# Three-layer forward pass with convolution, differential attention, feed-forward and gated mixing blocks

A Trainium2 kernel in Tile, and a series of changes to it. Each change is traced through the code, then its result is given.

The kernel keeps 256 tokens as two token tiles `h[0]` and `h[1]` in SBUF and streams most weight matrices through `make_next`, which loads a `raw` tile and splits it into a rounded `whi` part and a `wlo` remainder. `stage` multiplies `uth`/`utl` (or `ath`/`atl`, `yth`/`ytl`) by those units with three matmuls per product in `mm3`, alternating the token tiles in cuts of at most `lead` units, and calls `done(t, accs[t])` when a token tile is complete. `done` evacuates PSUM on ScalarE or VectorE, updates the residual or an activation, and in some stages transposes the result on TensorE through `ptile()` for the next stage. Slots of the tags `whi`, `wlo`, `raw`, `t2`, `t4`, `acc` and `pt` rotate. The scheduler orders all accesses by the dependencies it records while the code is traced, and a tile waits for its slot at its first write.

## The inputs

The reference program's inputs, by name, type and shape:

~~~text
x: float32 [1, 256, 1024]
p: float32 [2, 1, 256, 256]
conv_norm_g: float32 [1, 1024]
conv_w_pw1: float32 [1, 1024, 2048]
conv_b_pw1: float32 [1, 2048]
conv_dw_w: float32 [1, 31, 1024]
conv_dw_b: float32 [1, 1024]
conv_ln_g: float32 [1, 1024]
conv_ln_b: float32 [1, 1024]
conv_w_pw2: float32 [1, 1024, 1024]
conv_b_pw2: float32 [1, 1024]
attn_norm_g: float32 [1, 1024]
attn_w_qkv: float32 [1, 1024, 3072]
attn_q_norm_g: float32 [1, 64]
attn_k_norm_g: float32 [1, 64]
attn_lambda_q1: float32 [1, 64]
attn_lambda_k1: float32 [1, 64]
attn_lambda_q2: float32 [1, 64]
attn_lambda_k2: float32 [1, 64]
attn_sub_norm_g: float32 [1, 128]
attn_w_o: float32 [1, 1024, 1024]
rel_bias: float32 [32, 8]
ffn_norm_g: float32 [2, 1024]
ffn_w_gate: float32 [2, 1024, 2816]
ffn_w_up: float32 [2, 1024, 2816]
ffn_w_down: float32 [2, 2816, 1024]
ple_norm_g: float32 [2, 1024]
ple_w_gate: float32 [2, 1024, 1024]
ple_w_proj: float32 [2, 256, 1024]
norm_g_2: float32 [1, 1024]
w_in_2: float32 [1, 1024, 12288]
sgu_ln_g_2: float32 [1, 1024]
sgu_ln_b_2: float32 [1, 1024]
sgu_w_2: float32 [1, 8, 128, 128]
sgu_b_2: float32 [1, 8, 128]
pool_w_2: float32 [1, 4, 256, 256]
pool_b_2: float32 [1, 1024]
pool_scale_2: float32 [1, 1024]
conv_w_2: float32 [1, 3, 1024]
conv_b_2: float32 [1, 1024]
w_branch_a_2: float32 [1, 1024, 1024]
w_branch_b_2: float32 [1, 1024, 1024]
w_branch_c_2: float32 [1, 1024, 1024]
w_out_2: float32 [1, 1024, 1024]
final_g_2: float32 [1024]
~~~

## The kernel

This version passes the check below.

~~~python
import math
from contextlib import ExitStack
import numpy as np
import concourse.bass as bass
import concourse.tile as tile
from concourse import mybir
from concourse._compat import with_exitstack
from concourse.masks import make_identity
F32 = mybir.dt.float32
F32R = mybir.dt.float32r
AF = mybir.ActivationFunctionType
ALU = mybir.AluOpType
AX = mybir.AxisListType
P = 128
D = 1024
S = 256
NT = S // P
KD = D // P
DFF = 2816
KF = DFF // P
TAPS = 31
HEADS = 8
HD = 64
NB = 32
EPS = 1e-6
LN_EPS = 1e-5
NEG = -1.0e30
LAMBDA_INIT = 0.8 - 0.6 * math.exp(-0.3 * 1)
WINDOWS = (2, 4, 8, 16)
RW = 384
CONV_DVE = (0, 2, 6, 7)
CONV_POOL = (1, 3)
CONV_PE = (4, 5)
LOOKAHEAD = 4
LEAD = 5
WARM = 16
FILL = 4
def t5_buckets(dist):
    n = np.maximum(dist, 0)
    nf = np.maximum(n, 1).astype(np.float32)
    large = 16 + (
        np.log(nf / np.float32(16)) / np.float32(math.log(128 / 16)) * np.float32(16)
    ).astype(np.int32)
    return np.where(n < 16, n, np.minimum(large, NB - 1))
def shape_constants():
    i = np.arange(RW)
    dist = 255 - i
    hot = np.zeros((NB + 1, RW), np.float32)
    ok = dist >= 0
    hot[t5_buckets(dist)[ok], i[ok]] = 1.0
    hot[NB, ~ok] = 1.0
    s = np.arange(S)
    band = np.zeros((P, 4, 384), np.float32)
    for k, w in enumerate(WINDOWS):
        m = ((s[None, :] <= s[:, None]) & (s[None, :] > s[:, None] - w)).astype(np.float32)
        m /= np.minimum(s + 1, w).astype(np.float32)[:, None]
        m -= np.eye(S, dtype=np.float32)
        band[:, k, :S] = m[:, :P].T
        band[:, k, S:] = m[P:, P:].T
    return hot, band.reshape(P, 4 * 384)
@with_exitstack
def model_kernel(ctx: ExitStack, tc: tile.TileContext, I: dict, hot, band, out):
    nc = tc.nc
    PS = bass.MemoryType.PSUM
    def pool(name, bufs=1, **kw):
        return ctx.enter_context(tc.tile_pool(name=name, bufs=bufs, **kw))
    const = pool("const")
    p_raw = pool("raw", 4)
    p_hi = pool("whi", 8)
    p_lo = pool("wlo", 8)
    p_act = pool("act")
    p_bc = pool("bc", 2)
    p_t4 = pool("t4", 6)
    p_t2 = pool("t2", 4)
    p_sm = pool("sm", 4)
    p_acc = pool("acc", 2, space=PS)
    p_pt = pool("pt", 4, space=PS)
    p_dram = pool("dram", 1, space=bass.MemoryType.DRAM)
    n_tiles = [0]
    def nm(s):
        n_tiles[0] += 1
        return f"{s}_{n_tiles[0]}"
    def t4(shape=(P, D), dt=F32):
        return p_t4.tile(list(shape), dt, tag="t4", name=nm("t4"))
    def t2(shape=(P, 512), dt=F32):
        return p_t2.tile(list(shape), dt, tag="t2", name=nm("t2"))
    def sm(n, dt=F32):
        return p_sm.tile([P, n], dt, tag=f"sm{n}", name=nm("sm"))
    def acc():
        return p_acc.tile([P, D], F32, tag="acc", name=nm("acc"))
    def ptile():
        return p_pt.tile([P, 512], F32, tag="pt", name=nm("pt"))
    zero = const.tile([P, P], F32, name="zero")
    nc.vector.memset(zero, 0.0)
    pt = ptile()
    for _ in range(WARM):
        nc.tensor.matmul(pt[:, :P], zero, zero, start=True, stop=True)
    sig = sm(1)
    nc.scalar.activation(sig, zero[:, :1], AF.Sigmoid)
    ident = const.tile([P, P], F32, name="ident")
    make_identity(nc, ident)
    mhalf = const.tile([P, 16], F32, name="mhalf")
    nc.gpsimd.memset(mhalf, -0.5)
    def bc(src):
        t = p_bc.tile([P, D], F32, tag="bc", name=nm("bc"))
        nc.sync.dma_start(t, src.partition_broadcast(P))
        return t
    def split(dst_hi, dst_lo, src):
        nc.scalar.activation(dst_hi, src, AF.Copy)
        nc.vector.tensor_tensor(out=dst_lo, in0=src, in1=dst_hi.bitcast(F32), op=ALU.subtract)
    def split_scaled(dst_hi, dst_lo, src, f):
        nc.scalar.activation(dst_hi, src, AF.Copy, scale=f)
        nc.vector.scalar_tensor_tensor(out=dst_lo, in0=src, scalar=f, in1=dst_hi.bitcast(F32), op0=ALU.mult, op1=ALU.subtract)
    stream = []
    units = {}
    n_sub = [0]
    def add_unit(key, parts, width=1024):
        stream.append((key, parts, width))
    made = [0]
    rounding = {}
    def make_next():
        key, parts, width = stream[made[0]]
        made[0] += 1
        raw = p_raw.tile([P, 1024], F32, tag="raw", name=nm("raw"))
        for dst, src in parts:
            nc.sync.dma_start(dst(raw), src)
        hi = p_hi.tile([P, 1024], F32R, tag="whi", name=nm("whi"))
        lo = p_lo.tile([P, 1024], F32R, tag="wlo", name=nm("wlo"))
        rounding[key] = nc.scalar.activation(hi[:, :width], raw[:, :width], AF.Copy).ins
        for c in range(0, width, 512):
            s = slice(c, min(width, c + 512))
            eng = nc.gpsimd if n_sub[0] % 5 in (1, 3) else nc.vector
            n_sub[0] += 1
            eng.tensor_tensor(out=lo[:, s], in0=raw[:, s], in1=hi[:, s].bitcast(F32), op=ALU.subtract)
        units[key] = (hi, lo)
    order = {}
    def need(key):
        if not order:
            order.update((u[0], i) for i, u in enumerate(stream))
        while made[0] < min(len(stream), order[key] + 1 + LOOKAHEAD):
            make_next()
        return units[key]
    def add_full(key, w, nk=KD):
        for u in range(nk):
            add_unit((key, u), [(lambda raw: raw, w[u * P:(u + 1) * P, :])])
    def add_pair(key, wa, wb, c, n, kper):
        for u in range(KD // kper):
            add_unit((key, u), [
                (
                    lambda raw, h=h: raw.rearrange("p (k h n) -> p k h n", k=kper, h=2)[:, :, h, :],
                    w[u * kper * P:(u + 1) * kper * P, c:c + n].rearrange("(k p) n -> p k n", p=P),
                )
                for h, w in enumerate((wa, wb))
            ])
    w1 = I["conv_w_pw1"][0]
    for g in range(4):
        add_pair(("pw1", g), w1[:, :D], w1[:, D:], g * 256, 256, 2)
    add_full("pp0", I["ple_w_proj"][0], 2)
    add_full("pw2", I["conv_w_pw2"][0])
    def add_ffn(i):
        wg, wu = I["ffn_w_gate"][i], I["ffn_w_up"][i]
        for g in range(5):
            add_pair((f"gu{i}", g), wg, wu, g * 512, 512, 1)
        add_pair((f"gu{i}", 5), wg, wu, 2560, 256, 2)
        add_full(f"down{i}", I["ffn_w_down"][i], KF)
        add_full(f"ple{i}", I["ple_w_gate"][i])
    add_ffn(0)
    wqkv = I["attn_w_qkv"][0]
    for c in range(2):
        add_pair(("qk", c), wqkv[:, :D], wqkv[:, D:2 * D], c * 512, 512, 1)
    add_full("v", wqkv[:, 2 * D:])
    add_full("pp1", I["ple_w_proj"][1], 2)
    add_full("wo", I["attn_w_o"][0])
    add_ffn(1)
    win = I["w_in_2"][0]
    def add_win(j):
        add_full(("in", j), win[:, j * D:(j + 1) * D])
    for j in (1, 0, 2, 3, 4):
        add_win(j)
    for c in range(2):
        add_unit(("band", c), [(lambda raw: raw[:, :768], band[:, c * 768:(c + 1) * 768])], 768)
    add_win(5)
    for k in range(2):
        add_unit(("poolw", k), [(
            lambda raw: raw.rearrange("p (g n) -> p g n", g=4),
            I["pool_w_2"][0][:, k * P:(k + 1) * P, :].rearrange("g p n -> p g n"),
        )])
    for j in (7, 8, 6, 9):
        add_win(j)
    add_full("bra", I["w_branch_a_2"][0])
    add_win(10)
    add_full("brb", I["w_branch_b_2"][0])
    add_win(11)
    add_full("brc", I["w_branch_c_2"][0])
    add_full("wout", I["w_out_2"][0])
    def mm3(accs, lh, ll, wh, wl, start, stop):
        n = len(accs)
        for b in range(n):
            nc.tensor.matmul(accs[b], lh, wh[b], start=start, stop=False)
        for b in range(n):
            nc.tensor.matmul(accs[b], lh, wl[b], start=False, stop=False)
        for b in range(n):
            nc.tensor.matmul(accs[b], ll, wh[b], start=False, stop=stop)
    def stage(keys, lhs, done, kper=1, nb=2, lead=LEAD):
        accs = [acc(), acc()]
        n = len(keys)
        nk = n * kper
        cuts = list(range(n, 0, -lead))[::-1]
        lo_u = 0
        for cut in cuts:
            us = range(lo_u, cut)
            lo_u = cut
            for t in range(NT):
                for u in us:
                    wh, wl = (w.rearrange("p (k b n) -> p k b n", k=kper, b=nb) for w in need(keys[u]))
                    for k in range(kper):
                        kt = u * kper + k
                        lh, ll = lhs(t, kt)
                        mm3(
                            [accs[t][:, b * 512:(b + 1) * 512] for b in range(nb)], lh, ll,
                            [wh[:, k, b] for b in range(nb)], [wl[:, k, b] for b in range(nb)],
                            kt == 0, kt == nk - 1,
                        )
                if cut == n:
                    done(t, accs[t])
    uth = p_act.tile([P, KD, S], F32R, name="uth")
    utl = p_act.tile([P, KD, S], F32R, name="utl")
    def ut(t, kt):
        return uth[:, kt, t * P:(t + 1) * P], utl[:, kt, t * P:(t + 1) * P]
    def transposed(src, n, dst):
        for b0 in range(0, n, 4):
            m = min(4, n - b0)
            pt = ptile()
            for b in range(m):
                nc.tensor.transpose(pt[:, b * P:(b + 1) * P], src[:, (b0 + b) * P:(b0 + b + 1) * P], ident)
            dst(b0, m, pt[:, :m * P].rearrange("p (b n) -> p b n", b=m))
    def into(hi, lo, t, k0=0):
        def put(b0, m, pt):
            s = (slice(None), slice(k0 + b0, k0 + b0 + m), slice(t * P, (t + 1) * P))
            split(hi[s], lo[s], pt)
        return put
    def rstd_of(ssq, n, scale, eps, post=None):
        r = sm(n)
        nc.gpsimd.tensor_scalar(out=r, in0=ssq, scalar1=scale, scalar2=eps, op0=ALU.mult, op1=ALU.add)
        r2 = sm(n)
        nc.gpsimd.tensor_tensor(out=r2, in0=r, in1=mhalf[:, :n], op=ALU.pow)
        if post is not None:
            nc.gpsimd.tensor_scalar(out=r2, in0=r2, scalar1=post, scalar2=0.0, op0=ALU.mult, op1=ALU.add)
        return r2
    def norm_stat(x):
        junk = t4()
        ssq = sm(1)
        nc.scalar.activation(junk, x, AF.Square, accum_out=ssq)
        return rstd_of(ssq, 1, 1.0 / D, EPS)
    rstd = [None, None]
    def norm_ut(t, g):
        for c in range(2):
            s = slice(c * 512, (c + 1) * 512)
            u = t2()
            nc.vector.tensor_tensor(out=u, in0=h[t][:, s], in1=g[:, s], op=ALU.mult)
            transposed(u, 4, into(uth, utl, t, 4 * c))
        rstd[t] = norm_stat(h[t])
    h = []
    for t in range(NT):
        ht = p_act.tile([P, D], F32, name=f"h{t}")
        nc.sync.dma_start(ht, I["x"][0, t * P:(t + 1) * P, :])
        h.append(ht)
    g_conv = bc(I["conv_norm_g"][0])
    at = {}
    prt = const.tile([P, 96], F32, name="prt")
    def blocks(v):
        return v.rearrange("(j c) -> j c", c=P)
    def params(base, items):
        prow = t4((P, P))
        r0 = 0
        for name, src in items:
            n = src.shape[0]
            if src.shape[1] == HD:
                for c in range(2):
                    nc.sync.dma_start(prow[r0:r0 + n, c * HD:(c + 1) * HD], src)
            else:
                nc.sync.dma_start(prow[r0:r0 + n, :], src)
            at[name] = base + r0
            r0 += n
        pt = ptile()
        nc.tensor.transpose(pt[:, :r0], prow[:r0, :], ident[:r0, :r0])
        nc.vector.tensor_copy(prt[:, base:base + r0], pt[:, :r0])
        return base + r0
    def pcol(name, j=0):
        return prt[:, at[name] + j:at[name] + j + 1]
    base = params(0, [("b1", blocks(I["conv_b_pw1"][0])), ("dwb", blocks(I["conv_dw_b"][0]))])
    dww = t4((124, 2, P))
    nc.sync.dma_start(dww, I["conv_dw_w"][0].rearrange("k (j c) -> (k j) c", c=P).rearrange("(a r) c -> r a c", a=2))
    wdw = const.tile([P, 2, 124], F32, name="wdw")
    pt = ptile()
    for a in range(2):
        nc.tensor.transpose(pt[:, a * 124:(a + 1) * 124], dww[:, a, :], ident[:124, :124])
    nc.vector.tensor_copy(wdw, pt[:, :248].rearrange("p (a r) -> p a r", a=2))
    wdwf = wdw.rearrange("p a r -> p (a r)")
    rs = [norm_stat(h[t]) for t in range(NT)]
    for c in range(2):
        for t in range(NT):
            s = slice(c * 512, (c + 1) * 512)
            u = t2()
            nc.vector.scalar_tensor_tensor(
                out=u, in0=h[t][:, s], scalar=rs[t], in1=g_conv[:, s], op0=ALU.mult, op1=ALU.mult
            )
            transposed(u, 4, into(uth, utl, t, 4 * c))
    cbuf = p_act.tile([P, 2, KD, 288], F32, tag="bigA", name="cbuf")
    ubuf, cout = cbuf[:, 0], cbuf[:, 1]
    nc.gpsimd.memset(ubuf[:, :, 0:30], 0.0)
    def tap(k, j):
        return wdwf[:, k * KD + j:k * KD + j + 1]
    n_fill = [0]
    def filler():
        u = 3 + n_fill[0] // FILL
        n_fill[0] += 1
        return tc.issue_after(rounding[("pw1", min(u, 15) // 4), min(u, 15) % 4])
    def conv_dve(j, s0=0, n=S):
        o = cout[:, j, s0:s0 + n]
        for k in range(TAPS):
            src = ubuf[:, j, s0 + k:s0 + k + n]
            if k == 0:
                nc.vector.tensor_scalar(out=o, in0=src, scalar1=tap(k, j), scalar2=pcol("dwb", j), op0=ALU.mult, op1=ALU.add)
            else:
                nc.vector.scalar_tensor_tensor(out=o, in0=src, scalar=tap(k, j), in1=o, op0=ALU.mult, op1=ALU.add)
            yield
    prods = p_act.tile([P, 6, 4, S], F32, tag="bigB", name="prods")
    def conv_pool(j):
        tot = None
        for i, k0 in enumerate(range(0, TAPS, 4)):
            n = min(4, TAPS - k0)
            pr = prods[:, 3 * CONV_POOL.index(j) + (1 + i % 2 if i else 0)]
            for k in range(n):
                kw = dict(bias=pcol("dwb", j)) if k0 + k == 0 else {}
                with filler():
                    nc.scalar.activation(
                        pr[:, k, :], ubuf[:, j, k0 + k:k0 + k + S], AF.Identity if kw else AF.Copy, scale=tap(k0 + k, j), **kw
                    )
            if tot is None:
                tot = pr
            else:
                for k in range(0, n, 2):
                    s = slice(k, min(n, k + 2))
                    nc.gpsimd.tensor_tensor(out=tot[:, s, :], in0=tot[:, s, :], in1=pr[:, s, :], op=ALU.add)
        nc.gpsimd.tensor_tensor(out=tot[:, :2, :], in0=tot[:, :2, :], in1=tot[:, 2:, :], op=ALU.add)
        nc.gpsimd.tensor_tensor(out=cout[:, j, :S], in0=tot[:, 0, :], in1=tot[:, 1, :], op=ALU.add)
    def diags(j):
        out = []
        for k0 in range(0, TAPS, 8):
            n = min(8, TAPS - k0)
            dg = t4((P, 8, P))
            if j % 2:
                w = wdwf.rearrange("p (k j) -> p k j", j=KD)[:, k0:k0 + n, j]
                nc.gpsimd.tensor_tensor(
                    out=dg[:, :n, :], in0=ident.unsqueeze(1).to_broadcast([P, n, P]),
                    in1=w.unsqueeze(2).to_broadcast([P, n, P]), op=ALU.mult,
                )
            else:
                for k in range(n):
                    with filler():
                        nc.scalar.activation(dg[:, k, :], ident, AF.Copy, scale=tap(k0 + k, j))
            out += [dg[:, k, :] for k in range(n)]
        return out
    def conv_pe(j):
        cp = ptile()
        for k, dg in enumerate(diags(j)):
            last = nc.tensor.matmul(cp[:, :S], dg, ubuf[:, j, k:k + S], start=k == 0, stop=k == TAPS - 1)
        nc.scalar.activation(cout[:, j, :S], cp[:, :S], AF.Identity, bias=pcol("dwb", j))
        return last.ins
    def run(*gens):
        gens = list(gens)
        while gens:
            gens = [g for g in gens if next(g, 0) is None]
    for g in range(4):
        outs = []
        if g == 0:
            for jj in range(2):
                a = acc()
                outs += [(jj, half, a[:, half * 512:half * 512 + S]) for half in range(2)]
        else:
            for jj in range(2):
                a = ptile()
                outs += [(jj, half, a[:, half * S:(half + 1) * S]) for half in range(2)]
        for kts, os in [(range(2 * u, 2 * u + 2), outs) for u in range(4)] if g == 0 else [(range(KD), [o]) for o in outs]:
            for jj, half, o in os:
                c = half * 256 + jj * P
                for kt in kts:
                    wh, wl = (w[:, (kt % 2) * 512 + c:(kt % 2) * 512 + c + P] for w in need((("pw1", g), kt // 2)))
                    nc.tensor.matmul(o, wh, uth[:, kt, :], start=kt == 0, stop=False)
                    nc.tensor.matmul(o, wh, utl[:, kt, :], start=False, stop=False)
                    nc.tensor.matmul(o, wl, uth[:, kt, :], start=False, stop=kt == KD - 1)
        for jj in range(2):
            j = 2 * g + jj
            (_, _, ua), (_, _, ug) = outs[2 * jj:2 * jj + 2]
            sg = t2((P, S))
            nc.scalar.activation(sg, ug, AF.Sigmoid, bias=pcol("b1", KD + j))
            nc.vector.scalar_tensor_tensor(
                out=ubuf[:, j, 30:30 + S], in0=ua, scalar=pcol("b1", j), in1=sg, op0=ALU.add, op1=ALU.mult
            )
    for j in CONV_PE:
        last_conv = conv_pe(j)
    for j in CONV_POOL:
        conv_pool(j)
    for a, b in zip(CONV_DVE[::2], CONV_DVE[1::2]):
        run(conv_dve(a), conv_dve(b))
    if len(CONV_DVE) % 2:
        run(conv_dve(CONV_DVE[-1]))
    def ple_proj(i):
        pth = t2((P, 2, S), F32R)
        ptl = t2((P, 2, S), F32R)
        for t in range(NT):
            px = t2((P, 256))
            nc.sync.dma_start(px, I["p"][i, 0, t * P:(t + 1) * P, :])
            transposed(px, 2, into(pth, ptl, t))
        w = [need((f"pp{i}", k)) for k in range(2)]
        dst = p_act.tile([P, NT, D], F32, tag="m8", name=f"pproj{i}")
        for t in range(NT):
            for b in range(2):
                pt = ptile()
                s = slice(b * 512, (b + 1) * 512)
                for k in range(2):
                    ts = slice(t * P, (t + 1) * P)
                    mm3([pt], pth[:, k, ts], ptl[:, k, ts], [w[k][0][:, s]], [w[k][1][:, s]], k == 0, k == 1)
                nc.scalar.activation(dst[:, t, s], pt, AF.Copy)
        return dst
    pproj = ple_proj(0)
    g_ln = bc(I["conv_ln_g"][0])
    b_ln = bc(I["conv_ln_b"][0])
    for t in range(NT):
        a = acc()
        st = p_sm.tile([P, 2, 6], F32, tag="bn", name=nm("bn"))
        for c in range(2):
            for j in range(4 * c, 4 * c + 4):
                with tc.issue_after(last_conv):
                    nc.tensor.transpose(a[:, j * P:(j + 1) * P], cout[:, j, t * P:(t + 1) * P], ident)
            nc.vector.bn_stats(out=st[:, c, :], in_=a[:, c * 512:(c + 1) * 512])
        mv = sm(2)
        nc.vector.bn_aggr(out=mv, in_=st)
        r = rstd_of(mv[:, 1:2], 1, 1.0, EPS)
        for c in range(2):
            s = slice(c * 512, (c + 1) * 512)
            xn = t2()
            nc.vector.scalar_tensor_tensor(
                out=xn, in0=a[:, s], scalar=mv[:, 0:1], in1=g_ln[:, s], op0=ALU.subtract, op1=ALU.mult
            )
            nc.vector.scalar_tensor_tensor(out=xn, in0=xn, scalar=r, in1=b_ln[:, s], op0=ALU.mult, op1=ALU.add)
            def put(b0, m, pt, t=t, c=c):
                y = t2((P, m, P))
                nc.scalar.activation(y, pt, AF.Silu)
                s = (slice(None), slice(4 * c, 4 * c + 4), slice(t * P, (t + 1) * P))
                split(uth[s], utl[s], y)
            transposed(xn, 4, put)
    params(base, [
        ("cw", I["conv_w_2"][0].rearrange("k (j c) -> (k j) c", c=P)), ("cb", blocks(I["conv_b_2"][0])),
        ("sb", I["sgu_b_2"][0]), ("qg", I["attn_q_norm_g"]), ("kg", I["attn_k_norm_g"]), ("sg", I["attn_sub_norm_g"]),
    ])
    def residual(g):
        def done(t, a):
            for c in range(2):
                s = slice(c * 512, (c + 1) * 512)
                nc.vector.tensor_tensor(out=h[t][:, s], in0=a[:, s], in1=h[t][:, s], op=ALU.add)
            norm_ut(t, g)
        return done
    b_pw2 = bc(I["conv_b_pw2"][0])
    for t in range(NT):
        nc.gpsimd.tensor_tensor(out=h[t], in0=h[t], in1=b_pw2, op=ALU.add)
    g = bc(I["ffn_norm_g"][0])
    stage([("pw2", u) for u in range(KD)], ut, residual(g))
    def ffn(i):
        ath = p_act.tile([P, KF, S], F32R, tag="bigA", name=nm("ath"))
        atl = p_act.tile([P, KF, S], F32R, tag="bigB", name=nm("atl"))
        rs = list(rstd)
        for g in range(6):
            n = 512 if g < 5 else 256
            def done(t, acc, n=n, g=g):
                sg = t2((P, n))
                nc.scalar.activation(sg, acc[:, :n], AF.Silu, scale=rs[t])
                a = t2((P, n))
                nc.vector.scalar_tensor_tensor(out=a, in0=acc[:, n:2 * n], scalar=rs[t], in1=sg, op0=ALU.mult, op1=ALU.mult)
                transposed(a, n // P, into(ath, atl, t, 4 * g))
            if g < 5:
                stage([((f"gu{i}", g), u) for u in range(KD)], ut, done)
            else:
                stage([((f"gu{i}", g), u) for u in range(KD // 2)], ut, done, kper=2, nb=1, lead=LEAD // 2)
        gg = bc(I["ple_norm_g"][i])
        def at_(t, kt):
            return ath[:, kt, t * P:(t + 1) * P], atl[:, kt, t * P:(t + 1) * P]
        stage([(f"down{i}", u) for u in range(KF)], at_, residual(gg))
    def ple(i, pproj, g):
        rs = list(rstd)
        def done(t, acc):
            sg = t4()
            for c in range(2):
                s = slice(c * 512, (c + 1) * 512)
                nc.scalar.activation(sg[:, s], acc[:, s], AF.Sigmoid, scale=rs[t])
                nc.vector.tensor_tensor(out=sg[:, s], in0=sg[:, s], in1=pproj[:, t, s], op=ALU.mult)
                nc.vector.tensor_tensor(out=h[t][:, s], in0=h[t][:, s], in1=sg[:, s], op=ALU.add)
            norm_ut(t, g)
        stage([(f"ple{i}", u) for u in range(KD)], ut, done)
    ffn(0)
    g = bc(I["attn_norm_g"][0])
    ple(0, pproj, g)
    lam_in = t2((P, 4, HD))
    for n, src in enumerate(("attn_lambda_q1", "attn_lambda_k1", "attn_lambda_q2", "attn_lambda_k2")):
        nc.gpsimd.dma_start(lam_in[:, n, :], I[src][0].partition_broadcast(P))
    lp = t2((P, 2, HD))
    for c in range(2):
        nc.vector.tensor_tensor(out=lp[:, c, :], in0=lam_in[:, 2 * c, :], in1=lam_in[:, 2 * c + 1, :], op=ALU.mult)
    ls = sm(2)
    nc.vector.tensor_reduce(out=ls, in_=lp, op=ALU.add, axis=AX.X)
    le = sm(2)
    nc.scalar.activation(le, ls, AF.Exp)
    lam = const.tile([P, 1], F32, name="lam")
    nc.vector.scalar_tensor_tensor(out=lam, in0=le[:, 0:1], scalar=LAMBDA_INIT, in1=le[:, 1:2], op0=ALU.add, op1=ALU.subtract)
    subg = const.tile([P, 1], F32, name="subg")
    nc.vector.tensor_scalar(out=subg, in0=pcol("sg"), scalar1=1.0 - LAMBDA_INIT, scalar2=None, op0=ALU.mult)
    hot_sb = t2((NB + 1, RW))
    nc.gpsimd.dma_start(hot_sb, hot)
    rb = const.tile([NB + 1, HEADS], F32, name="rb")
    nc.gpsimd.memset(rb[NB:NB + 1, :], NEG)
    nc.gpsimd.dma_start(rb[:NB, :], I["rel_bias"])
    pt = ptile()
    nc.tensor.matmul(pt[:HEADS, :RW], rb, hot_sb, start=True, stop=True)
    rsb = t2((HEADS, RW))
    nc.vector.tensor_copy(rsb, pt[:HEADS, :RW])
    rd = p_dram.tile([HEADS, RW], F32, name="rd")
    nc.sync.dma_start(rd, rsb)
    skew = p_dram.tile([HEADS, P * (RW + 1)], F32, name="skew")
    nc.sync.dma_start(
        skew.rearrange("h (q i) -> q h i", i=RW + 1)[:, :, :RW], rd.unsqueeze(0).to_broadcast([P, HEADS, RW])
    )
    bias = p_act.tile([P, HEADS, S], F32, tag="m8", name="bias")
    nc.sync.dma_start(bias, skew[:, P - 1:P - 1 + P * RW].rearrange("h (q k) -> q h k", k=RW)[:, :, :S])
    ah = p_act.tile([P, 3, D, 2], F32R, tag="bigA", name="attn_hi")
    al = p_act.tile([P, 3, D, 2], F32R, tag="bigB", name="attn_lo")
    ahf = ah.rearrange("p a d t -> p a (d t)")
    alf = al.rearrange("p a d t -> p a (d t)")
    qkT = [(ahf[:, n].rearrange("p (h s) -> p h s", h=HEADS), alf[:, n].rearrange("p (h s) -> p h s", h=HEADS)) for n in range(2)]
    v_h, v_l = (x[:, 2].rearrange("p (t d) -> p t d", t=NT) for x in (ahf, alf))
    def project_qk(c):
        def done(t, acc):
            for n in range(2):
                s = slice(n * 512, (n + 1) * 512)
                gcol = pcol("qg" if n == 0 else "kg")
                x = t2()
                nc.scalar.activation(x, acc[:, s], AF.Copy, scale=rstd[t])
                sq = t2()
                nc.scalar.activation(sq, acc[:, s], AF.Square, scale=rstd[t])
                ss = sm(8)
                nc.vector.tensor_reduce(out=ss, in_=sq.rearrange("p (g d) -> p g d", d=HD), op=ALU.add, axis=AX.X)
                r = rstd_of(ss, 8, 1.0 / HD, EPS, HD ** -0.5 if n == 0 else None)
                nc.vector.tensor_tensor(
                    out=x.rearrange("p (g d) -> p g d", d=HD), in0=x.rearrange("p (g d) -> p g d", d=HD),
                    in1=r.unsqueeze(2).to_broadcast([P, 8, HD]), op=ALU.mult,
                )
                def put(b0, m, pt, t=t, n=n, c=c, gcol=gcol):
                    s = (slice(None), slice(4 * c, 4 * c + 4), slice(t * P, (t + 1) * P))
                    split_scaled(qkT[n][0][s], qkT[n][1][s], pt, gcol)
                transposed(x, 4, put)
        stage([(("qk", c), u) for u in range(KD)], ut, done)
    def softmax(t, h0, nh):
        nk = P * (t + 1)
        s = t4((P, 2, nh, nk))
        mx = p_sm.tile([P, 2, nh], F32, tag="mx", name=nm("mx"))
        nmx = p_sm.tile([P, 2, nh], F32, tag="nmx", name=nm("nmx"))
        sums = p_sm.tile([P, 2, nh], F32, tag="sums", name=nm("sums"))
        for c in range(2):
            lg = ptile().rearrange("p (h k) -> p h k", h=nh)
            r = slice(c * HD, (c + 1) * HD)
            qs = slice(t * P, (t + 1) * P)
            for hh in range(nh):
                (qh, ql), (kh, kl) = ((a[r, h0 + hh, :], b[r, h0 + hh, :]) for a, b in qkT)
                o = lg[:, hh, :]
                nc.tensor.matmul(o, qh[:, qs], kh[:, :nk], start=True, stop=False)
                nc.tensor.matmul(o, qh[:, qs], kl[:, :nk], start=False, stop=False)
                nc.tensor.matmul(o, ql[:, qs], kh[:, :nk], start=False, stop=True)
            nc.vector.tensor_tensor(out=s[:, c], in0=lg, in1=bias[:, h0:h0 + nh, S - nk:], op=ALU.add)
            nc.vector.tensor_reduce(out=mx[:, c], in_=s[:, c], op=ALU.max, axis=AX.X)
            nc.vector.tensor_scalar(out=nmx[:, c], in0=mx[:, c], scalar1=-1.0, scalar2=None, op0=ALU.mult)
            for hh in range(nh):
                i = slice(hh, hh + 1)
                nc.scalar.activation(s[:, c, hh, :], s[:, c, hh, :], AF.Exp, bias=nmx[:, c, i], accum_out=sums[:, c, i])
        return s, sums
    def weights(t, nh, s, sums, dst):
        nk = P * (t + 1)
        rs = p_sm.tile([P, 2, nh], F32, tag="rs", name=nm("rs"))
        nc.vector.reciprocal(rs, sums)
        r1 = p_sm.tile([P, nh], F32, tag="r1", name=nm("r1"))
        nc.vector.tensor_scalar(out=r1, in0=rs[:, 1], scalar1=lam, scalar2=None, op0=ALU.mult)
        pt = ptile()
        for hh in range(nh):
            i = slice(hh, hh + 1)
            nc.gpsimd.tensor_scalar(
                out=s[:, 1, hh, :], in0=s[:, 1, hh, :], scalar1=r1[:, i], scalar2=0.0, op0=ALU.mult, op1=ALU.add
            )
            nc.vector.scalar_tensor_tensor(
                out=s[:, 0, hh, :], in0=s[:, 0, hh, :], scalar=rs[:, 0, i], in1=s[:, 1, hh, :], op0=ALU.mult, op1=ALU.subtract
            )
            for b in range(t + 1):
                o = hh * nk + b * P
                nc.tensor.transpose(pt[:, o:o + P], s[:, 0, hh, b * P:(b + 1) * P], ident)
        split(dst[:, 0], dst[:, 1], pt)
    def attend(t, hd, a, wh, wl):
        vs = slice(hd * P, (hd + 1) * P)
        for b in range(t + 1):
            bs = slice(b * P, (b + 1) * P)
            nc.tensor.matmul(a, wh[:, bs], v_h[:, b, vs], start=b == 0, stop=False)
            nc.tensor.matmul(a, wh[:, bs], v_l[:, b, vs], start=False, stop=False)
            nc.tensor.matmul(a, wl[:, bs], v_h[:, b, vs], start=False, stop=b == t)
    def attn_out(t, c, a):
        sq = t2()
        nc.scalar.activation(sq, a, AF.Square)
        ss = sm(4)
        nc.vector.tensor_reduce(out=ss, in_=sq.rearrange("p (g d) -> p g d", d=P), op=ALU.add, axis=AX.X)
        r = rstd_of(ss, 4, 1.0 / P, EPS)
        on = t2()
        nc.vector.tensor_tensor(
            out=on.rearrange("p (g d) -> p g d", d=P), in0=a.rearrange("p (g d) -> p g d", d=P),
            in1=r.unsqueeze(2).to_broadcast([P, 4, P]), op=ALU.mult,
        )
        def put(b0, m, pt):
            s = (slice(None), slice(4 * c, 4 * c + 4), slice(t * P, (t + 1) * P))
            split_scaled(uth[s], utl[s], pt, subg)
        transposed(on, 4, put)
    sw = {}
    ahead = []
    def finish():
        (t, h0, nh), es = ahead.pop(0)
        p = p_bc if t == 0 else p_t4
        w = p.tile([P, 2, 512], F32R, tag="bc" if t == 0 else "t4", name=nm("sw"))
        weights(t, nh, *es, w)
        for hh in range(nh):
            sw[t, h0 + hh] = w[:, :, hh * 512 // nh:(hh + 1) * 512 // nh]
    for c in range(2):
        project_qk(c)
        for st in ((0, 4 * c, 4), (1, 4 * c, 2), (1, 4 * c + 2, 2)):
            ahead.append((st, softmax(*st)))
            if len(ahead) == 2:
                finish()
    finish()
    stage([("v", u) for u in range(KD)], ut, lambda t, a: split_scaled(v_h[:, t], v_l[:, t], a, rstd[t]))
    for t in range(NT):
        a = acc()
        for hd in range(HEADS):
            w = sw[t, hd]
            attend(t, hd, a[:, hd * P:(hd + 1) * P], w[:, 0], w[:, 1])
        for c in range(2):
            attn_out(t, c, a[:, c * 512:(c + 1) * 512])
    pproj = ple_proj(1)
    g = bc(I["ffn_norm_g"][1])
    stage([("wo", u) for u in range(KD)], ut, residual(g), lead=KD)
    ffn(1)
    g = bc(I["norm_g_2"][0])
    ple(1, pproj, g)
    yth = p_act.tile([P, 3, KD, S], F32R, tag="bigA", name="yth")
    ytl = p_act.tile([P, 3, KD, S], F32R, tag="bigB", name="ytl")
    def token_major(n):
        return (x[:, n].rearrange("p k s -> p (k s)").rearrange("p (t d) -> p t d", t=NT) for x in (yth, ytl))
    rs = list(rstd)
    def project(j, done):
        stage([(("in", j), u) for u in range(KD)], ut, done)
    swt = p_act.tile([P, 2, HEADS, P], F32R, tag="m8", name="swt")
    for b0 in range(0, 8, 4):
        sw = t2((P, 4, P))
        nc.gpsimd.dma_start(sw, I["sgu_w_2"][0, b0:b0 + 4].rearrange("g i j -> i g j"))
        nc.gpsimd.memset(sw[0:64, :, 64:128], 0.0)
        def put(_, m, pt, b0=b0):
            split(swt[:, 0, b0:b0 + 4, :], swt[:, 1, b0:b0 + 4, :], pt)
        transposed(sw.rearrange("p g j -> p (g j)"), 4, put)
    g_ln = bc(I["sgu_ln_g_2"][0])
    b_ln = bc(I["sgu_ln_b_2"][0])
    vh, vl = token_major(2)
    def done(t, a):
        v = t4()
        nc.scalar.activation(v, a, AF.Gelu_apprx_tanh, scale=rs[t])
        st = p_sm.tile([P, 2, 6], F32, tag="bn", name=nm("bn"))
        for c in range(2):
            nc.vector.bn_stats(out=st[:, c, :], in_=v[:, c * 512:(c + 1) * 512])
        mv = sm(2)
        nc.vector.bn_aggr(out=mv, in_=st)
        r = rstd_of(mv[:, 1:2], 1, 1.0, LN_EPS)
        nc.vector.tensor_scalar(out=v, in0=v, scalar1=mv[:, 0:1], scalar2=r, op0=ALU.subtract, op1=ALU.mult)
        nc.gpsimd.tensor_tensor(out=v, in0=v, in1=g_ln, op=ALU.mult)
        nc.gpsimd.tensor_tensor(out=v, in0=v, in1=b_ln, op=ALU.add)
        split(vh[:, t], vl[:, t], v)
    project(1, done)
    us = []
    def done(t, a):
        us.append(t4())
        nc.scalar.activation(us[t], a, AF.Gelu_apprx_tanh, scale=rs[t])
    project(0, done)
    def done(t, a):
        z = t4()
        nc.scalar.activation(z, a, AF.Silu, scale=rs[t])
        nc.gpsimd.tensor_tensor(out=us[t], in0=us[t], in1=z, op=ALU.mult)
    project(2, done)
    for t in range(NT):
        a = acc()
        for gi in range(8):
            o = a[:, gi * P:(gi + 1) * P]
            vs = slice(gi * P, (gi + 1) * P)
            nc.tensor.matmul(o, swt[:, 0, gi, :], vh[:, t, vs], start=True, stop=False)
            nc.tensor.matmul(o, swt[:, 0, gi, :], vl[:, t, vs], start=False, stop=False)
            nc.tensor.matmul(o, swt[:, 1, gi, :], vh[:, t, vs], start=False, stop=True)
        ya = t4()
        for gi in range(8):
            vs = slice(gi * P, (gi + 1) * P)
            nc.vector.scalar_tensor_tensor(
                out=ya[:, vs], in0=a[:, vs], scalar=pcol("sb", gi), in1=us[t][:, vs], op0=ALU.add, op1=ALU.mult
            )
        transposed(ya, KD, into(yth[:, 0], ytl[:, 0], t))
    ph, pl = token_major(1)
    project(3, lambda t, a: split_scaled(ph[:, t], pl[:, t], a, rs[t]))
    p_b = bc(I["pool_b_2"][0])
    p_s = bc(I["pool_scale_2"][0])
    zs = []
    def done(t, a):
        zs.append(t4())
        nc.scalar.activation(zs[t], a, AF.Silu, scale=rs[t])
        nc.gpsimd.tensor_tensor(out=zs[t], in0=zs[t], in1=p_s, op=ALU.mult)
    project(4, done)
    bands = []
    for c in range(2):
        bh, bl = (x[:, :768].rearrange("p (w s) -> p w s", w=2) for x in need(("band", c)))
        bands += [(bh[:, w], bl[:, w]) for w in range(2)]
    dth, dtl = yth[:, 2], ytl[:, 2]
    for w in range(4):
        bh, bl = bands[w]
        pt = ptile()
        for jj in range(2):
            cs = slice((2 * w + jj) * P, (2 * w + jj + 1) * P)
            o = pt[:, jj * S:(jj + 1) * S]
            nc.tensor.matmul(o, ph[:, 0, cs], bh[:, :S], start=True, stop=False)
            nc.tensor.matmul(o, ph[:, 0, cs], bl[:, :S], start=False, stop=False)
            nc.tensor.matmul(o, pl[:, 0, cs], bh[:, :S], start=False, stop=False)
            o = pt[:, jj * S + P:(jj + 1) * S]
            nc.tensor.matmul(o, ph[:, 1, cs], bh[:, S:], start=False, stop=False)
            nc.tensor.matmul(o, ph[:, 1, cs], bl[:, S:], start=False, stop=False)
            nc.tensor.matmul(o, pl[:, 1, cs], bh[:, S:], start=False, stop=True)
        s = slice(2 * w, 2 * w + 2)
        split(dth[:, s, :], dtl[:, s, :], pt.rearrange("p (j s) -> p j s", j=2))
    chs = []
    def done(t, a):
        chs.append(t4())
        nc.scalar.activation(chs[t], a, AF.Copy, scale=rs[t])
    project(5, done)
    pw = [[x.rearrange("p (g n) -> p g n", g=4) for x in need(("poolw", k))] for k in range(2)]
    for t in range(NT):
        a = acc()
        for w in range(4):
            for k in range(2):
                s = slice(t * P, (t + 1) * P)
                mm3([a[:, w * 256:(w + 1) * 256]], dth[:, 2 * w + k, s], dtl[:, 2 * w + k, s],
                    [pw[k][0][:, w]], [pw[k][1][:, w]], k == 0, k == 1)
        yb = t4()
        nc.vector.tensor_tensor(out=yb, in0=a, in1=p_b, op=ALU.add)
        nc.gpsimd.tensor_tensor(out=yb, in0=yb, in1=zs[t], op=ALU.mult)
        transposed(yb, KD, into(yth[:, 1], ytl[:, 1], t))
    m1 = p_act.tile([P, KD, 2 + S], F32, tag="m8", name="m1")
    nc.gpsimd.memset(m1[:, :, 0:2], 0.0)
    def done(t, a):
        nc.vector.scalar_tensor_tensor(out=chs[t], in0=a, scalar=rs[t], in1=chs[t], op0=ALU.mult, op1=ALU.mult)
        def put(b0, m, pt):
            nc.scalar.activation(m1[:, b0:b0 + m, 2 + t * P:2 + (t + 1) * P], pt, AF.Copy)
        transposed(chs[t], KD, put)
    project(7, done)
    zs2 = []
    def done(t, a):
        zs2.append(t4())
        nc.scalar.activation(zs2[t], a, AF.Silu, scale=rs[t])
    project(8, done)
    project(6, lambda t, a: nc.vector.scalar_tensor_tensor(
        out=zs2[t], in0=a, scalar=rs[t], in1=zs2[t], op0=ALU.mult, op1=ALU.mult
    ))
    for j0 in range(0, KD, 2):
        pt = ptile().rearrange("p (j s) -> p j s", j=2)
        for jj in range(2):
            for t in range(NT):
                nc.tensor.transpose(pt[:, jj, t * P:(t + 1) * P], zs2[t][:, (j0 + jj) * P:(j0 + jj + 1) * P], ident)
        y = t2((P, 2, S))
        for k in range(3):
            for jj in range(2):
                j = j0 + jj
                w = pcol("cw", k * KD + j)
                src = m1[:, j, k:k + S]
                if k == 0:
                    nc.vector.tensor_scalar(out=y[:, jj, :], in0=src, scalar1=w, scalar2=pcol("cb", j), op0=ALU.mult, op1=ALU.add)
                else:
                    nc.vector.scalar_tensor_tensor(out=y[:, jj, :], in0=src, scalar=w, in1=y[:, jj, :], op0=ALU.mult, op1=ALU.add)
        nc.vector.tensor_tensor(out=y, in0=pt, in1=y, op=ALU.mult)
        split(yth[:, 2, j0:j0 + 2, :], ytl[:, 2, j0:j0 + 2, :], y)
    merged = [None, None]
    for n, br in enumerate(("bra", "brb", "brc")):
        gs = []
        def done(t, a):
            gs.append(t4())
            nc.scalar.activation(gs[t], a, AF.Sigmoid, scale=rs[t])
        project(9 + n, done)
        def yt(t, kt, n=n):
            s = slice(t * P, (t + 1) * P)
            return yth[:, n, kt, s], ytl[:, n, kt, s]
        def done(t, a):
            for c in range(2):
                s = slice(c * 512, (c + 1) * 512)
                nc.vector.tensor_tensor(out=gs[t][:, s], in0=a[:, s], in1=gs[t][:, s], op=ALU.mult)
                if n:
                    eng = nc.gpsimd if n == 1 else nc.vector
                    eng.tensor_tensor(out=gs[t][:, s], in0=gs[t][:, s], in1=merged[t][:, s], op=ALU.add)
                if n == 2:
                    transposed(gs[t][:, s], 4, into(uth, utl, t, 4 * c))
            merged[t] = gs[t]
        stage([(br, u) for u in range(KD)], yt, done)
    accs = [acc(), acc()]
    g = bc(I["final_g_2"])
    w = [need(("wout", kt)) for kt in range(KD)]
    for t, cols in ((0, (0, 1)), (1, (0,)), (1, (1,))):
        for kt in range(KD):
            cs = [slice(c * 512, (c + 1) * 512) for c in cols]
            mm3([accs[t][:, c] for c in cs], *ut(t, kt), *([x[:, c] for c in cs] for x in w[kt]), kt == 0, kt == KD - 1)
    halves = [slice(c * 512, (c + 1) * 512) for c in range(2)]
    for t in range(NT):
        ss = sm(2)
        for c, s in enumerate(halves):
            nc.vector.tensor_tensor(out=h[t][:, s], in0=accs[t][:, s], in1=h[t][:, s], op=ALU.add)
            nc.scalar.activation(t2(), h[t][:, s], AF.Square, accum_out=ss[:, c:c + 1])
        ssq = sm(1)
        nc.vector.tensor_tensor(out=ssq, in0=ss[:, 0:1], in1=ss[:, 1:2], op=ALU.add)
        r = rstd_of(ssq, 1, 1.0 / D, EPS)
        o = t4()
        a, b = halves
        nc.vector.tensor_tensor(out=o[:, a], in0=h[t][:, a], in1=g[:, a], op=ALU.mult)
        nc.scalar.activation(o[:, a], o[:, a], AF.Copy, scale=r)
        nc.vector.scalar_tensor_tensor(out=o[:, b], in0=h[t][:, b], scalar=r, in1=g[:, b], op0=ALU.mult, op1=ALU.mult)
        for s in halves:
            nc.sync.dma_start(out[0, t * P:(t + 1) * P, s], o[:, s])
_INS = [
    "x", "p", "conv_norm_g", "conv_w_pw1", "conv_b_pw1", "conv_dw_w", "conv_dw_b", "conv_ln_g", "conv_ln_b",
    "conv_w_pw2", "conv_b_pw2", "attn_norm_g", "attn_w_qkv", "attn_q_norm_g", "attn_k_norm_g",
    "attn_lambda_q1", "attn_lambda_k1", "attn_lambda_q2", "attn_lambda_k2", "attn_sub_norm_g", "attn_w_o",
    "rel_bias", "ffn_norm_g", "ffn_w_gate", "ffn_w_up", "ffn_w_down", "ple_norm_g", "ple_w_gate", "ple_w_proj",
    "norm_g_2", "w_in_2", "sgu_ln_g_2", "sgu_ln_b_2", "sgu_w_2", "sgu_b_2", "pool_w_2", "pool_b_2",
    "pool_scale_2", "conv_w_2", "conv_b_2", "w_branch_a_2", "w_branch_b_2", "w_branch_c_2", "w_out_2",
    "final_g_2",
]
def kernel(**inputs):
    import concourse.bacc as bacc
    from concourse.bass_utils import run_bass_kernel_spmd
    nc = bacc.Bacc("TRN2", target_bir_lowering=False, num_devices=1)
    arrays = {f"in_{n}": np.ascontiguousarray(inputs[n]) for n in _INS}
    arrays["c_hot"], arrays["c_band"] = shape_constants()
    aps = {
        n: nc.dram_tensor(n, a.shape, mybir.dt.from_np(a.dtype), kind="ExternalInput").ap() for n, a in arrays.items()
    }
    out = nc.dram_tensor("out", (1, S, D), F32, kind="ExternalOutput").ap()
    with tile.TileContext(nc, schedule_with_timeline_sim=True) as tc:
        model_kernel(tc, {n: aps[f"in_{n}"] for n in _INS}, aps["c_hot"], aps["c_band"], out)
    r = run_bass_kernel_spmd(nc, [arrays], core_ids=[0])
    return r.results[0]["out"]
~~~

## The check

Each version is built for the chip and then run in the instruction-level simulator with its race detector on. The run must end, and the outputs must be finite and agree with the reference within bounds. A version can fail by a data race (a PSUM bank conflict among them), a semaphore race, a deadlock, NaN or inf, wrong values, a read of memory that it has not written, or a refusal by the build. The simulator fills memory that was never written with NaN and refuses most reads of bytes that still belong to an earlier tile. Tile gives a tile its slot at its first write; tiles of one tag take their slots in the order in which the code first writes them, while other ready work may be reordered; a deadlock over slots is found when the kernel is built.

## Change 1, to the kernel above

~~~diff
--- before.py
+++ after.py
@@ -32,9 +32,11 @@
 CONV_POOL = (1, 3)
 CONV_PE = (4, 5)
 LOOKAHEAD = 4
-LEAD = 5
+LEAD = 4
 WARM = 16
 FILL = 4
+WAIT_RES = (9, 14)
+WAIT_PLE = (14, 23)
 def t5_buckets(dist):
     n = np.maximum(dist, 0)
     nf = np.maximum(n, 1).astype(np.float32)
@@ -193,14 +195,34 @@
     add_win(11)
     add_full("brc", I["w_branch_c_2"][0])
     add_full("wout", I["w_out_2"][0])
+    count = [0]
+    pending = []
+    pin = [False]
+    def mm(out, lhsT, rhs, **kw):
+        i = nc.tensor.matmul(out, lhsT, rhs, **kw)
+        if pin[0]:
+            tc.keep_in_program_order(i)
+            pin[0] = False
+        count[0] += 1
+        while pending and pending[0][0] <= count[0]:
+            run_pending()
+    def run_pending():
+        pending.pop(0)[2](True)
+        pin[0] = True
+    def put_off(n, t, f):
+        pending.append((count[0] + n, t, f))
+        pending.sort(key=lambda x: x[0])
+    def before(t):
+        while any(p[1] == t for p in pending):
+            run_pending()
     def mm3(accs, lh, ll, wh, wl, start, stop):
         n = len(accs)
         for b in range(n):
-            nc.tensor.matmul(accs[b], lh, wh[b], start=start, stop=False)
+            mm(accs[b], lh, wh[b], start=start, stop=False)
         for b in range(n):
-            nc.tensor.matmul(accs[b], lh, wl[b], start=False, stop=False)
+            mm(accs[b], lh, wl[b], start=False, stop=False)
         for b in range(n):
-            nc.tensor.matmul(accs[b], ll, wh[b], start=False, stop=stop)
+            mm(accs[b], ll, wh[b], start=False, stop=stop)
     def stage(keys, lhs, done, kper=1, nb=2, lead=LEAD):
         accs = [acc(), acc()]
         n = len(keys)
@@ -211,6 +233,7 @@
             us = range(lo_u, cut)
             lo_u = cut
             for t in range(NT):
+                before(t)
                 for u in us:
                     wh, wl = (w.rearrange("p (k b n) -> p k b n", k=kper, b=nb) for w in need(keys[u]))
                     for k in range(kper):
@@ -227,12 +250,14 @@
     utl = p_act.tile([P, KD, S], F32R, name="utl")
     def ut(t, kt):
         return uth[:, kt, t * P:(t + 1) * P], utl[:, kt, t * P:(t + 1) * P]
-    def transposed(src, n, dst):
+    def transposed(src, n, dst, pinned=False):
         for b0 in range(0, n, 4):
             m = min(4, n - b0)
             pt = ptile()
             for b in range(m):
-                nc.tensor.transpose(pt[:, b * P:(b + 1) * P], src[:, (b0 + b) * P:(b0 + b + 1) * P], ident)
+                i = nc.tensor.transpose(pt[:, b * P:(b + 1) * P], src[:, (b0 + b) * P:(b0 + b + 1) * P], ident)
+                if pinned:
+                    tc.keep_in_program_order(i)
             dst(b0, m, pt[:, :m * P].rearrange("p (b n) -> p b n", b=m))
     def into(hi, lo, t, k0=0):
         def put(b0, m, pt):
@@ -253,12 +278,13 @@
         nc.scalar.activation(junk, x, AF.Square, accum_out=ssq)
         return rstd_of(ssq, 1, 1.0 / D, EPS)
     rstd = [None, None]
-    def norm_ut(t, g):
+    def norm_ut(t, g, update, wait):
         for c in range(2):
             s = slice(c * 512, (c + 1) * 512)
+            update(s)
             u = t2()
             nc.vector.tensor_tensor(out=u, in0=h[t][:, s], in1=g[:, s], op=ALU.mult)
-            transposed(u, 4, into(uth, utl, t, 4 * c))
+            put_off(wait[c], t, lambda pinned, u=u, c=c: transposed(u, 4, into(uth, utl, t, 4 * c), pinned))
         rstd[t] = norm_stat(h[t])
     h = []
     for t in range(NT):
@@ -457,10 +483,7 @@
     ])
     def residual(g):
         def done(t, a):
-            for c in range(2):
-                s = slice(c * 512, (c + 1) * 512)
-                nc.vector.tensor_tensor(out=h[t][:, s], in0=a[:, s], in1=h[t][:, s], op=ALU.add)
-            norm_ut(t, g)
+            norm_ut(t, g, lambda s: nc.vector.tensor_tensor(out=h[t][:, s], in0=a[:, s], in1=h[t][:, s], op=ALU.add), WAIT_RES)
         return done
     b_pw2 = bc(I["conv_b_pw2"][0])
     for t in range(NT):
@@ -491,12 +514,11 @@
         rs = list(rstd)
         def done(t, acc):
             sg = t4()
-            for c in range(2):
-                s = slice(c * 512, (c + 1) * 512)
+            def update(s):
                 nc.scalar.activation(sg[:, s], acc[:, s], AF.Sigmoid, scale=rs[t])
                 nc.vector.tensor_tensor(out=sg[:, s], in0=sg[:, s], in1=pproj[:, t, s], op=ALU.mult)
                 nc.vector.tensor_tensor(out=h[t][:, s], in0=h[t][:, s], in1=sg[:, s], op=ALU.add)
-            norm_ut(t, g)
+            norm_ut(t, g, update, WAIT_PLE)
         stage([(f"ple{i}", u) for u in range(KD)], ut, done)
     ffn(0)
     g = bc(I["attn_norm_g"][0])
@@ -660,6 +682,7 @@
     rs = list(rstd)
     def project(j, done):
         stage([(("in", j), u) for u in range(KD)], ut, done)
+    rs = list(rstd)
     swt = p_act.tile([P, 2, HEADS, P], F32R, tag="m8", name="swt")
     for b0 in range(0, 8, 4):
         sw = t2((P, 4, P))
~~~

The change sets LEAD to 4 and makes norm_ut queue its transposes through put_off, to be issued from mm after a set number of matmuls or from before(t). Two things are to be checked: whether every queued transposed call fills its part of uth and utl before a matmul reads that part, and whether the t2 slots held by queued u tiles leave enough for tiles written meanwhile.

With `LEAD = 4`, `cuts` is [4, 8] for eight units and ends in 18, 22 for `down`, so the last pass over `t = 1` holds four units of six matmuls, 24 in all; `wo`, with `lead=KD`, holds 48. Entries of `done(0)` fall due after 9 and 14 or after 14 and 23, inside that pass. Entries of `done(1)` fall due among the next stage's first 24 matmuls, which read only the `t = 0` part. Each write of `uth` and `utl` is thus traced ahead of its reader, and `before(t)` finds nothing left to issue.

When `ple(0)` returns, the `t = 0` transposes are traced and two `u` tiles hold two of four `t2` slots. `lam_in` and `lp` take the other two. `lam_in` is free once `lp` is written, which serves `hot_sb`; `lp` is free after `tensor_reduce`, which serves `rsb`. After `ple(1)` the two `sw` tiles fit the same free pair. The slots suffice.

Verdict: it passes the check.

Result: the version passed the check.

## Change 2, on top of change 1

~~~diff
--- before.py
+++ after.py
@@ -233,7 +233,6 @@
             us = range(lo_u, cut)
             lo_u = cut
             for t in range(NT):
-                before(t)
                 for u in us:
                     wh, wl = (w.rearrange("p (k b n) -> p k b n", k=kper, b=nb) for w in need(keys[u]))
                     for k in range(kper):
~~~

The change removes the before(t) call from stage, so queued transposes are issued only from mm as its count advances. Two things are to be checked: whether the waits in WAIT_RES and WAIT_PLE expire before the first matmul that reads the same token tile of uth and utl, and whether every entry in pending is issued when two stages are separated by other code.

`WAIT_RES = (9, 14)` and `WAIT_PLE = (14, 23)` count calls of `mm`. `mm3` makes six per unit with `nb=2`, and the cuts [4, 8] give four units per pass. `done(0)` is therefore followed by 24 calls for `t = 1` in the same stage, 48 in `wo`. `done(1)` is followed by 24 calls for `t = 0` in the next stage before a matmul reads the `t = 1` part. The largest wait is 23, so the `while pending` loop in `mm` traces every transpose ahead of its reader.

Between `ple(0)` and the `qk` stage stand `lam_in`, `lp`, `hot_sb`, `rsb` and a direct `nc.tensor.matmul(pt[:HEADS, :RW], rb, hot_sb, start=True, stop=True)`. Between `ple(1)` and `project(1)` stands the `swt` loop. This code touches neither `uth` nor `utl` and leaves `count` where it was, so the two `t = 1` entries fall due at calls 14 and 23 of the following stage. Their two `u` tiles leave two `t2` slots, which is what that code needs at once.

Verdict: it passes the check.

Result: the version passed the check.

## Change 3, on top of change 1

~~~diff
--- before.py
+++ after.py
@@ -218,11 +218,11 @@
     def mm3(accs, lh, ll, wh, wl, start, stop):
         n = len(accs)
         for b in range(n):
-            mm(accs[b], lh, wh[b], start=start, stop=False)
+            nc.tensor.matmul(accs[b], lh, wh[b], start=start, stop=False)
         for b in range(n):
-            mm(accs[b], lh, wl[b], start=False, stop=False)
+            nc.tensor.matmul(accs[b], lh, wl[b], start=False, stop=False)
         for b in range(n):
-            mm(accs[b], ll, wh[b], start=False, stop=stop)
+            nc.tensor.matmul(accs[b], ll, wh[b], start=False, stop=stop)
     def stage(keys, lhs, done, kper=1, nb=2, lead=LEAD):
         accs = [acc(), acc()]
         n = len(keys)
~~~

The change makes mm3 call nc.tensor.matmul directly in place of mm, so its matmuls no longer advance count or issue queued transposes. Two things are to be checked: whether the t2 slots suffice while queued u tiles wait for before(t), and whether before(t) issues every queued write of uth and utl ahead of the matmuls that read it.

`mm3` now calls `nc.tensor.matmul`, so `count[0]` stays at 0 through every stage and `before(t)` alone issues queued transposes. In the `ple` stage `done(0)` queues two `u` tiles during the last cut. The `before(1)` that follows looks for entries with `t = 1` and finds none. `done(1)` queues two more. When `ple(0)` returns, four `u` tiles hold all four `t2` slots.

`lam_in` is the next `t2` tile, and its DMA waits for a slot. A `u` tile is freed only by its transposes, which `before(0)` and `before(1)` trace inside `project_qk(0)`. Their `ptile()` tiles follow the `pt` of `nc.tensor.matmul(pt[:HEADS, :RW], rb, hot_sb, start=True, stop=True)` in tag order. That matmul reads `hot_sb`, a `t2` tile first written after `lam_in` and `lp`. The circle is closed with four slots held and none free.

`before(t)` does stand ahead of the matmuls that read each part of `uth` and `utl`. Those `qk` matmuls wait for the stuck transposes, so the eight units of `("qk", 0)` keep the `whi` slots.

Verdict: it deadlocks.

Result: the version deadlocked.

~~~text
DeadlockException: Deadlock detected!
Tile whi_530_3309 (needed by I-3311, InstActivation from kernel.py::131) is waiting for a slot of tag 'whi' of pool 'whi' (bufs=8); all of that tag's slots are held by whi_479_3050, whi_482_3064, whi_485_3078, whi_488_3092, whi_517_3222, whi_520_3236, whi_523_3250, whi_526_3264.
Tile t2_504_3163 (needed by I-3164, InstDMACopy from kernel.py::528) is waiting for a slot of tag 't2' of pool 't2' (bufs=4); all of that tag's slots are held by t2_491_3107, t2_492_3112, t2_498_3149, t2_499_3154.
Tile raw_593_3598 (needed by I-3599, InstDMACopy from kernel.py::128) is waiting for a slot of tag 'raw' of pool 'raw' (bufs=4); all of that tag's slots are held by raw_529_3306, raw_532_3320, raw_535_3334, raw_538_3348.
[cut]
~~~

## Change 4, to the kernel above

~~~diff
--- before.py
+++ after.py
@@ -32,7 +32,7 @@
 CONV_POOL = (1, 3)
 CONV_PE = (4, 5)
 LOOKAHEAD = 4
-LEAD = 5
+LEAD = 4
 WARM = 16
 FILL = 4
 def t5_buckets(dist):
@@ -491,8 +491,7 @@
         rs = list(rstd)
         def done(t, acc):
             sg = t4()
-            for c in range(2):
-                s = slice(c * 512, (c + 1) * 512)
+            def update(s):
                 nc.scalar.activation(sg[:, s], acc[:, s], AF.Sigmoid, scale=rs[t])
                 nc.vector.tensor_tensor(out=sg[:, s], in0=sg[:, s], in1=pproj[:, t, s], op=ALU.mult)
                 nc.vector.tensor_tensor(out=h[t][:, s], in0=h[t][:, s], in1=sg[:, s], op=ALU.add)
~~~

The change sets LEAD to 4 and, in done of ple, turns the loop over two column halves into a nested function update(s), keeping the norm_ut(t, g) call. Two things are to be checked: whether both halves of h[t] receive the gated pproj term before norm_ut reads them, and whether stage with the shorter cuts accumulates every unit once into each entry of accs.

`done` in `ple` now consists of `sg = t4()`, a `def update(s):` whose body is the Sigmoid, the product with `pproj[:, t, s]` and the add into `h[t][:, s]`, and then `norm_ut(t, g)`. A `def` binds a name and emits no instruction. `norm_ut` receives `t` and `g` only, and its loop goes straight to `u` from `h[t][:, s]` and `g[:, s]`. Neither half of `h[t]` receives the gated term, for either token tile, in `ple(0)` or in `ple(1)`.

`sg` has no first write and so takes no slot, and `h[t]`, `g` and `u` are all written before they are read, so the data stay finite. The attention, the later projections and the final residual all start from a residual that lacks this term.

In `stage`, `cuts` is [4, 8]. Each unit is multiplied once for `t = 0` and once for `t = 1`, with start at `kt == 0` and stop at `kt == nk - 1`. The sums in `accs` are complete, but those of `ple` are dropped, and the output is wrong.

Verdict: it gives wrong values.

Result: the version gave wrong values.

~~~text
output 0 (1, 256, 1024): relative error 9.583e-01 (under 2e-2 is asked for); farthest at (0, 64, 440): -3.3076412677764893 for 1.0099296569824219
~~~
